# A change to a kernel

A Trainium2 kernel in raw Bass. Each change is traced through the code before it is run; then its result is given, and at the end why.

## The inputs

From the reference program:

~~~python
D_MODEL = 2048
BATCH = 1
SEQ = 512
DEPTH = 1
DEC_BATCH = 8
DEC_SEQ = 8
PAST_LEN = 2048
PAGE_SIZE = 128
D_MIX = D_MODEL
W_A = D_MIX // 2
W_B = D_MIX - W_A
HD_A = 128
H_A = W_A // HD_A
CHUNK = 128
H_B = 8
DV_B = W_B // H_B
DH_B = DV_B // 2
D_IN = 2 * W_A + 3 * W_B
D_FF = (11 * D_MODEL) // 4
CONV_W = 3
Q_BLOCK = 128
EPS = 1e-6
SPARE_NUM = 5
SPARE_DEN = 4
kernel_name = 'hymba_gmlp_diffattn_convffn_step'
_drawn_inputs = setup_inputs
def setup_inputs(seed: int = 0) -> dict:
    key = jax.random.key(seed)
    ks = jax.random.split(key, 26)
    n_pages = PAST_LEN // PAGE_SIZE
    n_phys = (DEC_BATCH * n_pages * SPARE_NUM) // SPARE_DEN
    f32 = jnp.float32
    nrm = lambda k, shape, s: jax.random.normal(k, shape, f32) * s
    gain = lambda k, n: 1.0 + 0.05 * jax.random.normal(k, (DEPTH, n), f32)
    perm = jax.random.permutation(ks[5], n_phys)[:DEC_BATCH * n_pages]
    return {
        'x_prompt': nrm(ks[0], (BATCH, SEQ, D_MODEL), 1.0),
        'x_sample': nrm(ks[1], (DEC_BATCH, DEC_SEQ, D_MODEL), 1.0),
        'cache_k': nrm(ks[2], (DEPTH, n_phys, PAGE_SIZE, H_B, DV_B), 1.0),
        'cache_v': nrm(ks[3], (DEPTH, n_phys, PAGE_SIZE, H_B, DV_B), 1.0),
        'state_conv': nrm(ks[4], (DEPTH, DEC_BATCH, CONV_W - 1, 2 * D_FF), 1.0),
        'page_table': perm.reshape(DEC_BATCH, n_pages).astype(jnp.int32),
        'g_pre_mix': gain(ks[6], D_MODEL),
        'w_in': nrm(ks[7], (DEPTH, D_MODEL, D_IN), D_MODEL ** -0.5),
        'g_v_a': 1.0 + 0.05 * jax.random.normal(ks[8], (DEPTH, H_A, HD_A), f32),
        'w_s': nrm(ks[9], (DEPTH, H_A, CHUNK, CHUNK), CHUNK ** -0.5),
        'b_s': 1.0 + 0.1 * jax.random.normal(ks[10], (DEPTH, H_A, CHUNK), f32),
        'lam_q1': nrm(ks[11], (DEPTH, DH_B), 0.1),
        'lam_k1': nrm(ks[12], (DEPTH, DH_B), 0.1),
        'lam_q2': nrm(ks[13], (DEPTH, DH_B), 0.1),
        'lam_k2': nrm(ks[14], (DEPTH, DH_B), 0.1),
        'g_subln': gain(ks[15], DV_B),
        'w_out': nrm(ks[16], (DEPTH, D_MIX, D_MODEL), D_MIX ** -0.5),
        'g_post_mix': gain(ks[17], D_MODEL),
        'g_pre_ffn': gain(ks[18], D_MODEL),
        'w_up': nrm(ks[19], (DEPTH, D_MODEL, 2 * D_FF), D_MODEL ** -0.5),
        'w_conv': nrm(ks[20], (DEPTH, CONV_W, 2 * D_FF), CONV_W ** -0.5),
        'b_conv': nrm(ks[21], (DEPTH, 2 * D_FF), 0.02),
        'w_down': nrm(ks[22], (DEPTH, D_FF, D_MODEL), D_FF ** -0.5),
        'g_post_ffn': gain(ks[23], D_MODEL),
    }
def setup_inputs(seed=0):
    import zlib
    import numpy as np
    out = dict(_drawn_inputs(seed))
    spreads = {}
    factors = {'b_conv': 3.502}
    for name, (base, spread) in spreads.items():
        noise = np.random.default_rng([zlib.crc32(name.encode()), seed]).standard_normal(out[name].shape)
        drawn = base * np.exp(spread * noise) if base else spread * noise
        out[name] = __import__('jax').numpy.asarray(drawn.astype(out[name].dtype))
    for name, factor in factors.items():
        out[name] = (out[name] * factor).astype(out[name].dtype)
    return out
~~~

## The kernel

This version passes the check below. Parts that the changes do not touch are left out, as marked.

~~~python
import numpy as np
import concourse.bass as bass
from concourse import mybir
P = 128
ALU = mybir.AluOpType
ACT = mybir.ActivationFunctionType
AX = mybir.AxisListType
F32 = mybir.dt.float32
F32R = mybir.dt.float32r
I32 = mybir.dt.int32
D = 2048
SEQ = 512
DB, DT = 8, 8
NS = DB * DT
T = SEQ + NS
TH = T // 2
KD = D // P
# ... lines 18 to 23 left out
KF = FF // P
GRP = 4
ROUNDS = KF // GRP
# ... lines 27 to 30 left out
UNIT = 1024
# ... lines 32 to 36 left out
OPS = 7
SLOTS = 3
A11, A12, A21, A22 = range(4)
O_A11, O_S1, O_S3, O_S2, O_A12, O_A22, O_S4 = range(OPS)
B12 = OPS
# ... lines 42 to 44 left out
FIRST_USE = ((0, A11), (0, A12), (0, A21), (0, A22), (1, A11), (1, A21), (1, A12), (1, A22))
U_END = U_FFN + 2 * KD
U_WIDE = U_OUT + 6
HM = KD // 2
MID0, LAST0 = 4, 7
MP = GRP // 2 * (LAST0 - MID0)
MW = MP * P
N_FIRST = HM * MID0
N_MID = OPS * HM
LAST_PARTS = ((0, 7), (7, 10), (10, 13), (13, 16))
IN_UNITS = 4 * (IN1 - IN0)
UNITS = U_FFN + 2 * 2 * KF + KF * KD // 8 + IN_UNITS
IN_N = IN1 - IN0
IN_OPS = OPS * IN_N
UP0 = 2
UP_RING = 4 + OPS * (KF - UP0)
UP_OPS = IN_OPS + 4 + UP_RING
PLAIN = (A11, A21, A12, A22)
# ... lines 63 to 86 left out
def seq(n, o):
    return 4 + OPS * (n - UP0) + ops_of(n).index(o)
# ... lines 89 to 92 left out
FIRST_ORDER = [(mm, r) for mm in range(HM) for r in range(MID0)]
LAST_ORDER = ([(0, mm, r) for r in range(LAST0, ROUNDS) for mm in range(2)]
              + [(0, mm, r) for mm in range(2, HM) for r in range(LAST0, ROUNDS)]
              + [(1, mm, r) for mm in range(HM) for r in range(LAST0, ROUNDS)])
DN_RAW = (A21, A11, A22, A12)
MID_AT = UP_OPS + N_FIRST
LAST_AT = MID_AT + N_MID
def mid_order(m):
    return EDGE_ORDER if m == HM - 1 else OP_ORDER
def mid_at(m, o):
    return MID_AT + OPS * m + mid_order(m).index(o)
def last_slot(k):
    return (k + KD - 7) % KD
def in_order(n):
    return EDGE_ORDER if n == IN0 else OP_ORDER
def in_seq(n, o):
    return OPS * (n - IN0) + in_order(n).index(o)
def ring(at_):
    return (at_ - IN_OPS - 4) % SLOTS
def first_last(mm):
    return UP_OPS + GRP * mm + GRP - 1
def last_last(half, mm):
    return LAST_AT + max(p for p, (a, b, _) in enumerate(LAST_ORDER) if (a, b) == (half, mm))
def down_unit(r, mm):
    return U_FFN + 4 + 24 * r + 16 + mm - (4 if r == ROUNDS - 1 else 0)
# ... lines 118 to 126 left out
def build(nc, xT, wstream, kpages, vpages, state, ptab, consts, lams, wsT, wblk, bs,
# ... lines 128 to 136 left out
    def sb(name, shape, dt=F32, at=None):
# ... lines 138 to 146 left out
        return nc.alloc_sbuf_tensor_at(name, shape, dt, offset=off)
    xh_at = top[0]
    xh = sb("xh", [P, KD, T], F32R)
    xl = sb("xl", [P, KD, T], F32R)
    wraw = sb("wraw", [P, RAW, UNIT])
    wh = sb("wh", [P, HL, UNIT], F32R)
    wl = sb("wl", [P, HL, UNIT], F32R)
# ... lines 154 to 166 left out
    t_hi = nc.alloc_sbuf_tensor_at("t_hi", [P, 4, HK, TH], F32R, offset=free0)
    t_sums = nc.alloc_sbuf_tensor_at("t_sums", [P, 4, HK, TH], F32, offset=a[0])
# ... lines 169 to 180 left out
    sq0 = nc.alloc_sbuf_tensor_at("sq0", [P, 2, 2, T], F32, offset=a[0] - 4 * T * 4)
    acc0 = nc.alloc_sbuf_tensor_at("acc0", [P, 2, T], F32, offset=a[0] + 2 * T * 4)
# ... lines 183 to 224 left out
    xo = nc.alloc_sbuf_tensor_at("xo", [P, 2, 2, KD, TH], F32R, offset=xh_at)
    places = [xh_at + q * 2 * HK * TH * 4 for q in range(4)] + [free0 + q * 2 * HK * TH * 4 for q in range(3)]
    ro = [places[q] for q in (0, 2, 3, 4, 1, 5, 6, 5)]
    reg = [nc.alloc_sbuf_tensor_at(f"reg{o}", [P, 2, HK, TH], F32R, offset=ro[o]) for o in range(OPS + 1)]
    raw_of = {o: nc.alloc_sbuf_tensor_at(f"opraw{o}", [P, HK, TH], F32, offset=ro[o] + HK * TH * 4)
              for o in (O_S1, O_S3, O_S2, O_A22)}
    w_at = xh_at + 2 * KD * T * 4
    def unit_at(name, q, dt):
        return nc.alloc_sbuf_tensor_at(name, [P, UNIT], dt, offset=w_at + q * UNIT * 4)
# ... lines 234 to 239 stand in the diff
    ia = [unit_at(f"ia{q}", (0, 6, 1, 2)[q], F32) for q in range(4)]
    ih = [unit_at(f"ih{q}", 3 + q, F32R) for q in range(SLOTS)]
    il = [unit_at(f"il{q}", 7 + q, F32R) for q in range(SLOTS)]
    assert RAW + 2 * HL == 10 and OPS % SLOTS == 1
# ... lines 244 to 251 left out
    wmore = sb("wmore", [P, 2, UNIT], at=d)
    assert d[1] <= mix_at and max(ro) + 2 * HK * TH * 4 <= mix_at
    early = nc.alloc_sbuf_tensor_at("early", [P, H - 1, T], F32, offset=free0)
    assert (H - 1) * T <= PSLOTS // 2 * H * P
    mix = nc.alloc_sbuf_tensor_at("mix", [P, KD, T], F32, offset=mix_at)
    f = [mix_at, 0]
    p1 = [nc.alloc_sbuf_tensor_at(f"p1_{i}", [P, TH], F32, offset=R_at + i * TH * 4) for i in range(2)]
# ... lines 259 to 267 left out
    y = nc.alloc_sbuf_tensor_at("y", [P, KD, T], F32, offset=free0)
    g = [free0 + KD * T * 4, 0]
    gq = nc.alloc_sbuf_tensor_at("gq", [P, 8, MP, TH], F32R, offset=g[0])
# ... lines 271 to 314 left out
    u_hi, u_lo, u_sum, u_used = (sem(x) for x in ("unit_hi", "unit_lo", "unit_sum", "unit_used"))
# ... lines 316 to 323 left out
    gd_landed = m_landed
    g_hi, g_lo = sem("g_hi"), sem("g_lo")
# ... lines 326 to 328 left out
    v, sc, pl, te, sy = nc.vector, nc.scalar, nc.gpsimd, nc.tensor, nc.sync
# ... lines 330 to 338 left out
    def w_split_hi(base, c, per=0, j=0):
# ... lines 340 to 342 left out
        sc.activation(wh[:, c % HL, :], wraw[:, c % RAW, :], ACT.Copy).then_inc(w_hi, 1)
# ... lines 344 to 347 left out
    def unit_mm(bank, base, c, hi, lo, k0, nk, first, last, col=0, per=0, j=0, k_sem=None):
# ... lines 349 to 362 left out
    def tile_mm(bank, base, c, per=0, j=0, k_sem=None):
        unit_mm(bank, base, c, xh, xl, 0, 8, True, False, per=per, j=j, k_sem=k_sem).then_inc(w_used, 1)
        unit_mm(bank, base, c + 1, xh, xl, 8, 8, False, True, per=per, j=j, k_sem=k_sem).then_inc(w_used, 1)
# ... lines 366 to 393 left out
    def view(half_k, half_t, k0, k1):
        return mix[:, HK * half_k + k0:HK * half_k + k1, TH * half_t:TH * (half_t + 1)]
    MID_SRC = {O_A11: A11, O_S1: A21, O_S3: A11, O_S2: A11, O_A12: A12, O_A22: A22, O_S4: A12}
# ... lines 397 to 399 left out
    def staged_at(o):
        j = 3 * STAGED.index(o)
        return [t[:, j:j + 3, :].rearrange("p k n -> p (k n)") for t in (xl, xh)]
    def mid_form(o, i):
# ... lines 404 to 407 left out
        return xl[:, k, cols], xh[:, k, cols]
# ... lines 409 to 437 left out
    def _(sp):
# ... lines 439 to 443 left out
        for q, (k0, k1) in enumerate(X_PARTS):
            sp.dma_start(xraw[:, k0:k1, :], xT[:, k0:k1, :]).then_inc(x_landed[q], 16)
# ... lines 446 to 471 left out
        in_load(IN0, A11)
        sp.wait_ge(w_lo, 8)
        in_load(IN0, A21)
        sp.wait_ge(w_used, 5)
        in_load(IN0, A22)
        in_load(IN0, A12)
        qk_store(0)
        for n in range(IN0, IN1):
            if n + 1 < IN1:
                sp.wait_ge(u_lo, in_seq(n, O_S1) + 1)
                in_load(n + 1, A21)
# ... lines 483 to 489 left out
            if n + 1 < IN1:
                sp.wait_ge(u_sum, 4 * (n - IN0) + 4)
                in_load(n + 1, A11)
                sp.wait_ge(u_lo, in_seq(n, O_A22) + 1)
                in_load(n + 1, A22)
                sp.wait_ge(u_lo, in_seq(n, O_S4) + 1)
                in_load(n + 1, A12)
# ... lines 497 to 500 left out
        sp.wait_ge(u_sum, 4 * (IN1 - IN0))
# ... lines 502 to 553 left out
        def raw_part(t, k0, k1, n0, n1):
            return xo[:, t, 1, k0:k1, n0:n1].bitcast(F32)
# ... lines 556 to 581 left out
        def up_load(p, role):
            u = row_of(up_unit(p, role))
            raw = ua if p else za
            sp.dma_start(raw[role][:], wstream[u * P:(u + 1) * P, :]).then_inc(u_landed[role], 16)
        sp.wait_ge(w_lo, U_END - 3)
        up_load(0, A11)
        sp.wait_ge(w_lo, U_END - 2)
        up_load(0, A12)
        sp.wait_ge(w_used, U_END - 3)
        up_load(0, A21)
        sp.wait_ge(w_used, U_END - 1)
        up_load(0, A22)
        sp.wait_ge(w_used, U_END)
        sp.wait_ge(u_hi, IN_OPS + 3)
        up_load(1, A11)
        up_load(1, A21)
# ... lines 598 to 600 left out
        up_load(1, A12)
        up_load(1, A22)
# ... lines 603 to 605 left out
        for role in PLAIN:
# ... lines 607 to 611 left out
        for n in range(UP0, KF):
            if n + 1 < KF:
                sp.wait_ge(u_lo, at(n, O_S1) + 1)
                up_load(n + 1, A21)
            g_store(n - 1 if n > UP0 else 0)
            if n + 1 < KF:
                sp.wait_ge(u_sum, 4 * IN_N + 4 * (n - UP0 + 1))
                up_load(n + 1, A11)
                sp.wait_ge(u_lo, at(n, O_A22) + 1)
                up_load(n + 1, A22)
                sp.wait_ge(u_lo, at(n, O_S4) + 1)
                up_load(n + 1, A12)
            if n == UP0:
                g_store(1)
        def g_load(r):
            sp.dma_start(xh[:, GRP * r:GRP * r + GRP, :].bitcast(F32), g_d[GRP * r:GRP * r + GRP].rearrange("k p n -> p k n")
                         ).then_inc(gd_landed[r], 16)
        def last_g_load(i):
            k0, k1 = LAST_PARTS[i]
            sp.dma_start(xh[:, last_slot(k0):last_slot(k0) + k1 - k0, :].bitcast(F32),
                         g_d[GRP * LAST0 + k0:GRP * LAST0 + k1].rearrange("k p n -> p k n")).then_inc(gd_landed[i], 16)
        def unit_load(q, r, mm):
            u = row_of(down_unit(r, mm))
            sp.dma_start(ua[DN_RAW[q % 4]][:], wstream[u * P:(u + 1) * P, :]).then_inc(u_landed[DN_RAW[q % 4]], 16)
        def first_unit_load(q):
            if q >= 4:
                sp.wait_ge(u_lo, UP_OPS + q - 3)
            elif DN_RAW[q] == A11:
                sp.wait_ge(u_sum, 4 * IN_N + 4 * (KF - UP0))
            else:
                sp.wait_ge(u_lo, at(KF - 1, {A21: O_S1, A22: O_A22, A12: O_S4}[DN_RAW[q]]) + 1)
            mm, r = FIRST_ORDER[q]
            unit_load(q, r, mm)
# ... lines 645 to 651 stand in the diff
                sp.wait_ge(u_lo, LAST_AT + p_ - 3)
            elif DN_RAW[p_] == A11:
                sp.wait_ge(u_sum, 4 * IN_N + 4 * (KF - UP0) + 4 * HM)
            else:
                sp.wait_ge(u_lo, mid_at(HM - 1, {A21: O_S1, A22: O_A22, A12: O_S4}[DN_RAW[p_]]) + 1)
            _, mm, r = LAST_ORDER[p_]
            unit_load(p_, r, mm)
# ... lines 659 to 667 left out
            for i, ap in enumerate(staged_at(o)):
                sp.dma_start(ap.bitcast(F32), form_d[STAGED.index(o), i]).then_inc(form_landed[STAGED.index(o)], 16)
        sp.wait_ge(g_stored[1], 16 * 8)
        sp.wait_ge(g_stored[0], 16 * 8)
        first_unit_load(0)
# ... lines 673 to 688 stand in the diff
        for c_ in range(2):
            for half in range(2):
                quarter_load(2 * c_ + half, c_, half)
        for q in range(7, N_FIRST):
            first_unit_load(q)
            if q == 14:
# ... lines 695 to 701 stand in the diff
            sp.wait_ge(u_lo, MID_AT - 3 + q)
            mid_load(0, role)
        sp.wait_ge(form_stored, 16 + 96)
        for q, o in enumerate(STAGED):
            sp.wait_ge(u_used, MID_AT - 3 + q)
            form_load(o)
# ... lines 708 to 717 stand in the diff
            mid_load(m + 1, A12)
        last_unit_load(0)
        sp.wait_ge(u_used, mid_at(HM - 1, O_A12) + 1)
        last_g_load(1)
        for p_ in range(1, 4):
            last_unit_load(p_)
        sp.wait_ge(u_used, mid_at(HM - 1, O_A22) + 1)
        last_g_load(2)
        sp.wait_ge(u_used, LAST_AT)
# ... lines 727 to 731 left out
        for p_ in range(4, len(LAST_ORDER)):
# ... lines 733 to 743 left out
    def _(act):
        def first_split_hi(u):
            act.wait_ge(w_landed[u % RAW], 16 * (u // RAW + 1))
            sc.activation(wh[:, u, :], wraw[:, u % RAW, :], ACT.Copy).then_inc(w_hi, 1)
        first_split_hi(0)
        act.wait_ge(c_landed, 16)
        def x_squares(k0, k1):
            for k in range(k0, k1):
# ... lines 752 to 755 left out
        def x_scale(k0, k1):
            for k in range(k0, k1):
                act.wait_ge(x_lo, k + 1)
                sc.activation(xraw[:, k, :], xraw[:, k, :], ACT.Copy, scale=cs[:, C_PRE + k:C_PRE + k + 1]
                              ).then_inc(x_scaled, 1)
        for q, (k0, k1) in enumerate(X_PARTS):
            act.wait_ge(x_landed[q], 16)
            for k in range(k0, k1):
                sc.activation(xh[:, k, :], xraw[:, k, :], ACT.Copy, scale=cs[:, C_PRE + k:C_PRE + k + 1]
# ... lines 765 to 781 left out
        def in_hi(n, o):
            q = in_seq(n, o)
            i = n - IN0
            if o == O_A11:
                act.wait_ge(u_landed[A11], 16 * i + 16)
            elif o == O_A12:
                act.wait_ge(u_landed[A12], 16 * i + 16)
            elif o == O_A22:
                act.wait_ge(u_landed[A22], 16 * i + 16)
            else:
                act.wait_ge(u_sum, 4 * i + {O_S3: 1, O_S1: 2, O_S2: 3, O_S4: 4}[o])
            if q < SLOTS:
                act.wait_ge(w_used, U_QK + 6 + q)
            else:
                act.wait_ge(u_used, q - SLOTS + 1)
            src = {O_A11: A11, O_S1: A21, O_S3: A11, O_S2: A11, O_A12: A12, O_A22: A22, O_S4: A12}[o]
            sc.activation(ih[q % SLOTS][:], ia[src][:], ACT.Copy).then_inc(u_hi, 1)
        def t_split_hi(o):
            act.wait_ge(t_sum, 4 if o in (O_S1, O_S3) else 8)
            for c_ in range(2):
                k0, k1 = 4 * c_, 4 * c_ + 4
                sc.activation(t_hi[:, T_FORM[o], k0:k1, :], t_sums[:, T_FORM[o], k0:k1, :], ACT.Copy
                              ).then_inc(t_hid, 1)
        def in_p1(n):
            act.wait_ge(u_used, in_seq(n, O_A11) + 1)
            wait_past(act, u2_done, n - IN0)
            sc.activation(ip1[:], prod(n, O_A11), ACT.Copy).then_inc(p1_done, 1)
        def sample_cols(h):
# ... lines 810 to 813 left out
            for z in range(2):
                o = 2 * DT * t + DT * z
                sc.activation(qst[t][DH * z:DH * z + DH, :, o:o + DT],
                              zt[t][0][DH * z:DH * z + DH, SEQ:T].rearrange("p (b n) -> p b n", b=DB),
                              ACT.Copy).then_inc(smp, 1)
            act.wait_ge(k_evac, h + 1)
            sc.activation(kns[:, :, h, :], zt[t][1][:, SEQ:T].rearrange("p (b n) -> p b n", b=DB), ACT.Copy
# ... lines 821 to 847 left out
        for u in range(U_V, U_V + 4):
# ... lines 849 to 851 left out
            else:
                act.wait_ge(u_used, IN_OPS - SLOTS + u - U_V)
            sc.activation(wh[:, u % HL, :], wraw[:, u % RAW, :], ACT.Copy).then_inc(w_hi, 1)
        for c in range(4):
            w_split_hi(U_V, c)
        def batch(j, first=False, last=False):
            wait_past(act, s["spv_ready"], j)
            def copy_scores(g_):
                act.wait_ge(pg_used, 2 * PAGES * j + 4 * g_ + 4)
                sc.activation(S[:, SEQ * g_:SEQ * (g_ + 1)], pb[:, 2 + g_ % 2, :], ACT.Copy
# ... lines 862 to 901 left out
            sc.activation(vaT[:], vg[:], ACT.Copy, scale=cs[:, bass.ds(C_VA + j, 1)]).then_inc(s["va_gained"], 1)
# ... lines 903 to 936 left out
        def mix_hi(t, k):
# ... lines 938 to 943 left out
            if k == KD - 1:
                act.wait_ge(s["b_done"], H)
                n = TH if t == 0 else SEQ - TH
                ins = sc.activation(xo[:, t, 0, k, 0:n], po[:, TH * t:TH * t + n], ACT.Copy)
                if t:
                    act.wait_ge(s["bs_done"], DB)
                    ins = sc.activation(xo[:, t, 0, k, n:TH], bsmp[:, H - 1, :], ACT.Copy)
            else:
                ins = sc.activation(xo[:, t, 0, k, :], mix_raw(t, k), ACT.Copy)
            ins.then_inc(m_hi, 1)
        def out_hi(u):
            act.wait_ge(*out_landed(u))
            act.wait_ge(w_used, u - 3)
            sc.activation(wh[:, u % HL, :], out_raw(u), ACT.Copy).then_inc(w_hi, 1)
# ... lines 958 to 963 left out
        def out_copy(t, m):
            act.wait_ge(c_landed, 16)
            sc.activation(mix_half(t, m), out_bank(t, m), ACT.Copy, scale=cs[:, C_POST + m:C_POST + m + 1]
# ... lines 967 to 980 left out
        def fill_hi(o):
            i = FORMS.index(o)
            for c_ in range(2):
                k0, k1 = 4 * c_, 4 * c_ + 4
                if o in (O_A11, O_A12, B12, O_S4):
                    act.wait_ge(f_scaled, HK * i + k1)
                    src = view(*{O_A11: (0, 0), O_A12: (1, 0), B12: (0, 1), O_S4: (1, 1)}[o], k0, k1)
                else:
                    act.wait_ge(f_raw, 2 * (i - 4) + c_ + 1)
                    src = raw_of[o][:, k0:k1, :]
                sc.activation(reg[o][:, 0, k0:k1, :], src, ACT.Copy).then_inc(f_hi, 1)
        def first_hi(q, role):
            act.wait_ge(u_landed[role], 16 * IN_N + 16)
            act.wait_ge(w_used, U_END + (-3, -2, -2, -1)[role])
            sc.activation(zh[role][:], za[role][:], ACT.Copy).then_inc(u_hi, 1)
# ... lines 996 to 1031 left out
        first_hi(3, A22)
# ... lines 1033 to 1037 left out
        def unit_hi(n, o):
            q = seq(n, o)
            if o == O_A11:
                act.wait_ge(u_landed[A11], 16 * IN_N + 16 * n + 16)
            elif o == O_A12:
                act.wait_ge(u_landed[A12], 16 * IN_N + 16 * n + 16)
            elif o == O_A22:
                act.wait_ge(u_landed[A22], 16 * IN_N + 16 * n + 16)
            else:
                act.wait_ge(u_sum, 4 * IN_N + 4 * (n - UP0) + {O_S3: 1, O_S1: 2, O_S2: 3, O_S4: 4}[o])
            act.wait_ge(u_used, IN_OPS + 4 + q - SLOTS + 1)
            src = {O_A11: A11, O_S1: A21, O_S3: A11, O_S2: A11, O_A12: A12, O_A22: A22, O_S4: A12}[o]
            sc.activation(uh[q % SLOTS][:], ua[src][:], ACT.Copy).then_inc(u_hi, 1)
        def plain_hi(role):
# ... lines 1052 to 1054 left out
            sc.activation(uh[q % SLOTS][:], ua[role][:], ACT.Copy).then_inc(u_hi, 1)
        def c11(n):
            if n:
                act.wait_ge(u_used, (at(n, O_A12) if n >= UP0 else plain_at(A12)) + 1)
# ... lines 1059 to 1065 left out
            sc.activation(ubs[n % 2][0][:, 2:2 + TH], prod(n, O_A12), ACT.Copy).then_inc(c11_done, 1)
# ... lines 1067 to 1081 left out
        def p1_copy(n):
# ... lines 1083 to 1086 left out
            sc.activation(p1[n % 2][:], prod(n, O_A11), ACT.Copy).then_inc(p1_done, 1)
# ... lines 1088 to 1090 left out
        plain_hi(A11)
        plain_hi(A21)
        fill_hi(O_S1)
        plain_hi(A12)
        fill_hi(O_S3)
        plain_hi(A22)
        fill_hi(O_S2)
        fill_hi(O_A22)
        o_ = ops_of(UP0)
# ... lines 1100 to 1132 left out
        def ring_hi(at_, raw):
            act.wait_ge(u_used, at_ - SLOTS + 1)
            n_ = raw.shape[-1]
            sc.activation(uh[ring(at_)][:, 0:n_], raw, ACT.Copy).then_inc(u_hi, 1)
        def first_hi_(q):
            role = DN_RAW[q % 4]
            act.wait_ge(u_landed[role], 16 * (IN_N + KF + q // 4 + 1))
            ring_hi(UP_OPS + q, ua[role][:])
        def mid_hi(m, o):
            if o in (O_A11, O_A12, O_A22):
# ... lines 1143 to 1149 stand in the diff
            ring_hi(LAST_AT + p_, ua[role][:])
# ... lines 1151 to 1177 stand in the diff
                quarter_hi(2, 4)
                quarter_hi(3, 5)
            if q == 16:
                act.wait_ge(g_sum, 8 + 4)
                quarter_hi(2, 5)
            if q == 18:
                quarter_hi(0, 6)
                quarter_hi(4, 7)
            if q == 25:
                act.wait_ge(form_stored, 16 + 96)
                quarter_hi(1, 5)
                quarter_hi(3, 2)
# ... lines 1190 to 1197 stand in the diff
        last_hi(2)
        last_g_hi(2)
        last_g_hi(3)
        last_hi(3)
        def y_square(half, k):
            act.wait_ge(dn_done, KD + KD * half + k + 1)
            wait_past(act, y_acc, X_ADDS + (KD - 1) * half + k - 1)
            if k < 2:
                act.wait_ge(u_used, LAST_AT)
            cols = slice(TH * half, TH * (half + 1))
            sc.activation(sql[:, k % 2, cols], y[:, k, cols], ACT.Square).then_inc(y_sq, 1)
# ... lines 1209 to 1215 stand in the diff
                if half and mm == 0:
                    root(0, 0, 6)
                for k in range(2 * mm, 2 * mm + 2):
                    y_square(half, k)
        root(1, 2, 7)
    @block.gpsimd
    def _(pool):
# ... lines 1223 to 1297 left out
        def ring_lo(at_, q):
            pool.wait_ge(u_hi, at_ + 1)
            pl.tensor_tensor(ul[ring(at_)][:], ua[DN_RAW[q % 4]][:], uh[ring(at_)][:].bitcast(F32),
                             ALU.subtract).then_inc(u_lo, 1)
        pool.wait_ge(u_lo, UP_OPS)
        for q in range(N_FIRST):
# ... lines 1304 to 1307 left out
        pool.wait_ge(u_lo, LAST_AT)
        for p_ in range(len(LAST_ORDER)):
            ring_lo(LAST_AT + p_, p_)
    @block.vector
    def _(dve):
# ... lines 1313 to 1315 left out
        def add_x_squares(k0, k1):
            for k in range(k0, k1):
# ... lines 1318 to 1320 left out
        for q, (k0, k1) in enumerate(X_PARTS):
            dve.wait_ge(x_landed[q], 16)
            for k in range(k0, k1):
                dve.wait_ge(x_hi, k + 1)
                v.scalar_tensor_tensor(out=xl[:, k, :], in0=xraw[:, k, :], scalar=cs[:, C_PRE + k:C_PRE + k + 1],
                                       in1=xh[:, k, :].bitcast(F32), op0=ALU.mult, op1=ALU.subtract
# ... lines 1327 to 1376 left out
        def in_lo(n, o):
            q = in_seq(n, o)
            dve.wait_ge(u_hi, q + 1)
            src = {O_A11: A11, O_S1: A21, O_S3: A11, O_S2: A11, O_A12: A12, O_A22: A22, O_S4: A12}[o]
            v.tensor_tensor(il[q % SLOTS][:], ia[src][:], ih[q % SLOTS][:].bitcast(F32),
                            ALU.subtract).then_inc(u_lo, 1)
        def in_s3(n):
            dve.wait_ge(u_landed[A21], 16 * (n - IN0) + 16)
            dve.wait_ge(u_lo, in_seq(n, O_A11) + 1)
            v.tensor_tensor(ia[A11][:], ia[A11][:], ia[A21][:], ALU.subtract).then_inc(u_sum, 1)
        def in_s1(n):
            dve.wait_ge(u_landed[A22], 16 * (n - IN0) + 16)
            dve.wait_ge(u_sum, 4 * (n - IN0) + 1)
            v.tensor_tensor(ia[A21][:], ia[A21][:], ia[A22][:], ALU.add).then_inc(u_sum, 1)
        def in_s2(n):
            dve.wait_ge(u_lo, in_seq(n, O_S3) + 1)
            v.tensor_tensor(ia[A11][:], ia[A22][:], ia[A11][:], ALU.subtract).then_inc(u_sum, 1)
        def in_s4(n):
            dve.wait_ge(u_sum, 4 * (n - IN0) + 3)
            dve.wait_ge(u_lo, in_seq(n, O_A12) + 1)
            v.tensor_tensor(ia[A12][:], ia[A12][:], ia[A11][:], ALU.subtract).then_inc(u_sum, 1)
# ... lines 1398 to 1676 left out
        def fill_sum(o, c_):
            k0, k1 = 4 * c_, 4 * c_ + 4
# ... lines 1679 to 1683 left out
            elif o == O_S3:
                ins = v.tensor_tensor(out, view(1, 1, k0, k1), view(0, 1, k0, k1), ALU.subtract)
            elif o == O_S2:
                dve.wait_ge(f_raw, 3 + c_)
                ins = v.tensor_tensor(out, raw_of[O_S3][:, k0:k1, :], view(0, 0, k0, k1), ALU.add)
            else:
                dve.wait_ge(f_raw, 5 + c_)
                dve.wait_ge(u_used, plain_at(A21) + 1)
                ins = v.tensor_tensor(out, view(1, 0, k0, k1), raw_of[O_S2][:, k0:k1, :], ALU.subtract)
            ins.then_inc(f_raw, 1)
        def fill_lo(o, c_):
            i = FORMS.index(o)
            k0, k1 = 4 * c_, 4 * c_ + 4
# ... lines 1697 to 1701 left out
            if o in (O_A11, O_A12, B12, O_S4):
                src = view(*{O_A11: (0, 0), O_A12: (1, 0), B12: (0, 1), O_S4: (1, 1)}[o], k0, k1)
            else:
                src = raw_of[o][:, k0:k1, :]
            v.tensor_tensor(reg[o][:, 1, k0:k1, :], src, reg[o][:, 0, k0:k1, :].bitcast(F32),
                            ALU.subtract).then_inc(f_lo, 1)
        def first_lo(q, role):
            dve.wait_ge(u_hi, IN_OPS + q + 1)
# ... lines 1710 to 1744 left out
        for k in range(0, KD, 2):
            h_two(1, k)
            if k == 2:
                first_lo(3, A22)
# ... lines 1749 to 1757 left out
        def unit_lo(n, o):
            q = seq(n, o)
            dve.wait_ge(u_hi, at(n, o) + 1)
            src = {O_A11: A11, O_S1: A21, O_S3: A11, O_S2: A11, O_A12: A12, O_A22: A22, O_S4: A12}[o]
            v.tensor_tensor(ul[q % SLOTS][:], ua[src][:], uh[q % SLOTS][:].bitcast(F32),
                            ALU.subtract).then_inc(u_lo, 1)
        def sum_s3(n):
            dve.wait_ge(u_landed[A21], 16 * IN_N + 16 * n + 16)
            dve.wait_ge(u_lo, at(n, O_A11) + 1)
            v.tensor_tensor(ua[A11][:], ua[A11][:], ua[A21][:], ALU.subtract).then_inc(u_sum, 1)
        def sum_s1(n):
            dve.wait_ge(u_landed[A22], 16 * IN_N + 16 * n + 16)
            dve.wait_ge(u_sum, 4 * IN_N + 4 * (n - UP0) + 1)
            v.tensor_tensor(ua[A21][:], ua[A21][:], ua[A22][:], ALU.add).then_inc(u_sum, 1)
        def sum_s2(n):
            dve.wait_ge(u_lo, at(n, O_S3) + 1)
            v.tensor_tensor(ua[A11][:], ua[A22][:], ua[A11][:], ALU.subtract).then_inc(u_sum, 1)
        def sum_s4(n):
            dve.wait_ge(u_sum, 4 * IN_N + 4 * (n - UP0) + 3)
            dve.wait_ge(u_lo, at(n, O_A12) + 1)
            v.tensor_tensor(ua[A12][:], ua[A12][:], ua[A11][:], ALU.subtract).then_inc(u_sum, 1)
# ... lines 1779 to 1788 left out
        def second_half(n, t, base_, prod_):
            to = ubs[n % 2][t]
            v.tensor_tensor(to[:, 2 + TH:2 + SEQ], base_[:, 0:SEQ - TH], prod_[:, 0:SEQ - TH], ALU.add)
            return v.tensor_tensor(smp_new(to), by_seq(base_[:, SEQ - TH:TH]), by_seq(prod_[:, SEQ - TH:TH]),
# ... lines 1793 to 1819 left out
        def plain_lo(role):
            q = PLAIN.index(role)
            dve.wait_ge(u_hi, plain_at(role) + 1)
            v.tensor_tensor(ul[q % SLOTS][:], ua[role][:], uh[q % SLOTS][:].bitcast(F32), ALU.subtract).then_inc(u_lo, 1)
        def plain_out(t):
            dve.wait_ge(u_used, plain_at(A22) + 1)
# ... lines 1826 to 1842 left out
        plain_lo(A11)
        plain_lo(A21)
        forms(fill_sum, O_S1, O_S3, O_S2)
        forms(fill_lo, O_S1)
        plain_lo(A12)
        forms(fill_lo, O_S3)
        plain_lo(A22)
# ... lines 1850 to 1856 left out
        o_ = ops_of(UP0)
# ... lines 1858 to 1899 left out
            unit_lo(n, o_[5])
            sums_u(n)
            sum_c22(n)
            unit_lo(n, o_[6])
# ... lines 1904 to 1915 stand in the diff
                            ).then_inc(g_lo, 1)
        def quarter_sum(to, a_, b_, op):
            v.tensor_tensor(flat(gq_raw[:, to]), flat(gq_raw[:, a_]), flat(gq_raw[:, b_]), op).then_inc(g_sum, 1)
        for k in range(KD):
# ... lines 1920 to 1936 left out
                dve.wait_ge(u_used, first_last(m // 2) + 1)
            else:
                dve.wait_ge(dn_ready, m // 2 + 1)
            v.tensor_copy(halves(y[:, m, :]), tile_out(2 * (m % 4))).then_inc(dn_done, 1)
# ... lines 1941 to 1967 stand in the diff
            dve.wait_ge(u_used, mid_at(m, O_A11) + 1)
            if m == 0:
                dve.wait_ge(dn_done, KD)
            v.tensor_tensor(y_at(m, 0, 0), y_at(m, 0, 0), prod(m, O_A11), ALU.add).then_inc(p1_done, 1)
        def y_p5(m):
            dve.wait_ge(u_used, mid_at(m, O_S1) + 1)
            v.tensor_tensor(y_at(m, 1, 1), y_at(m, 1, 1), prod(m, O_S1), ALU.add).then_inc(c22_done, 1)
        def y_p7(m):
            dve.wait_ge(u_used, mid_at(m, O_S3) + 1)
            dve.wait_ge(c22_done, IN_N + KF + m + 1)
            v.tensor_tensor(y_at(m, 1, 1), y_at(m, 1, 1), prod(m, O_S3), ALU.add).then_inc(u3_done, 1)
        def y_u(m):
            dve.wait_ge(u_used, mid_at(m, O_S2) + 1)
# ... lines 1981 to 1984 left out
        def y_p2(m):
            dve.wait_ge(u_used, mid_at(m, O_A12) + 1)
            dve.wait_ge(p1_done, IN_N + KF - UP0 + m + 1)
            v.tensor_tensor(y_at(m, 0, 0), y_at(m, 0, 0), prod(m, O_S2), ALU.add).then_inc(c11_done, 1)
        def y_p4(m):
            dve.wait_ge(u_used, mid_at(m, O_A22) + 1)
            dve.wait_ge(u2_done, IN_N + KF - UP0 + m + 1)
            v.tensor_tensor(y_at(m, 1, 0), y_at(m, 1, 0), prod(m, O_A22), ALU.add).then_inc(c21_done, 1)
        def y_p3(m):
            dve.wait_ge(u_used, mid_at(m, O_S4) + 1)
            dve.wait_ge(u2_done, IN_N + KF - UP0 + m + 1)
            v.tensor_tensor(y_at(m, 0, 1), y_at(m, 0, 1), prod(m, O_S4), ALU.add).then_inc(c12_done, 1)
        def last_sum(half, m):
            if m % 2:
                dve.wait_ge(u_used, last_last(half, m // 2) + 1)
# ... lines 2000 to 2013 left out
                v.scalar_tensor_tensor(out=y[:, q, cols], in0=y[:, q, cols], scalar=cs[:, C_LAST + q:C_LAST + q + 1],
                                       in1=hres[:, q, cols], op0=ALU.mult, op1=ALU.add).then_inc(y_done, 1)
        for m in range(KD):
            first_sum(m)
# ... lines 2018 to 2024 stand in the diff
                dve.wait_ge(g_sum, 8 + 2)
# ... lines 2026 to 2049 stand in the diff
            if m < HM - 1:
                mid_s2(m)
            y_p1(m)
            mid_lo(m, o_[3])
            if m == HM - 1:
                mid_s2(m)
            y_p5(m)
            mid_lo(m, o_[4])
            mid_s4(m)
            y_p7(m)
# ... lines 2060 to 2071 stand in the diff
            for m in range(KD):
                if m:
                    add_squares(half, m - 1)
                last_sum(half, m)
                if half and m == 2:
# ... lines 2077 to 2083 left out
    def _(pe):
# ... lines 2085 to 2094 left out
        unit_mm(4, U_QK, 4, xh, xl, 0, 8, True, False).then_inc(w_used, 1)
        sum_squares(6, (x_acc, X_ADDS, acc0[:, 0, :]), (x_acc, X_ADDS, acc0[:, 1, :]))
        unit_mm(4, U_QK, 5, xh, xl, 8, 8, False, True).then_inc(w_used, 1)
        pe.wait_ge(sq_root, 1)
        tile_mm(6, U_QK, 6)
        def in_op(n, o):
# ... lines 2101 to 2130 left out
            out, h_, l_ = prod(n, o), ih[q % SLOTS], il[q % SLOTS]
            opens, again = o in (O_A11, O_S1, O_S3, O_S2), o in (O_A12, O_A22, O_S4)
            for k in range(HK):
# ... lines 2134 to 2139 left out
                else:
                    kk, half = {O_A11: (k, 0), O_A12: (HK + k, 0), O_S4: (HK + k, 1)}[o]
                    xhk, xlk = xh[:, kk, TH * half:TH * (half + 1)], xl[:, kk, TH * half:TH * (half + 1)]
# ... lines 2143 to 2163 left out
        unit_mm(4, U_V, 0, xh, xl, 0, 8, True, False).then_inc(w_used, 1)
        unit_mm(4, U_V, 1, xh, xl, 8, 8, False, True).then_inc(w_used, 1)
# ... lines 2166 to 2170 left out
        def batch(j):
            def half_unit(n):
                m = unit_mm(0, U_HEADS, n // 2, xh, xl, 4 * n % KD, 4, n % 4 == 0, n % 4 == 3,
# ... lines 2174 to 2389 left out
        for role in (A11, A21, A12, A22):
# ... lines 2391 to 2438 left out
        for role in PLAIN:
# ... lines 2440 to 2443 left out
        def first_unit(q, mm, r):
            at_ = UP_OPS + q
            pe.wait_ge(u_lo, at_ + 1)
            for a in range(2):
# ... lines 2448 to 2450 left out
                for kk in range(GRP):
                    k = GRP * r + kk
                    if mm == 0 and a == 0:
                        pe.wait_ge(g_lo, k + 1)
# ... lines 2455 to 2464 left out
        def mid_op(m_, o):
            at_ = mid_at(m_, o)
            pe.wait_ge(u_lo, at_ + 1)
            two_back = IN_N + KF + m_ - 1
            if o == O_A11:
# ... lines 2470 to 2473 left out
                if m_ == 0:
                    pe.wait_ge(g_lo, KD + OPS)
# ... lines 2476 to 2492 left out
            b_ = bank(m_, {O_S2: O_A11, O_A12: O_S2}.get(o, o))
# ... lines 2494 to 2502 left out
        def last_unit(p_, half, mm, r):
            at_ = LAST_AT + p_
            pe.wait_ge(u_lo, at_ + 1)
            for a in range(2):
# ... lines 2507 to 2515 left out
                for kk in range(GRP):
                    k = GRP * (r - LAST0) + kk
                    if half == 0 and mm == 0 and a == 0:
                        pe.wait_ge(g_lo, KD + OPS + k + 1)
# ... lines 2520 to 2529 left out
        for q, (mm, r) in enumerate(FIRST_ORDER):
# ... lines 2531 to 2538 left out
        for p_, (half, mm, r) in enumerate(LAST_ORDER):
# ... lines 2540 to 2614 left out
~~~

## The check

Each version is built for the chip and then run in the instruction-level simulator with its race detector on. The run must end, and the outputs must be finite and agree with the reference within bounds. A version can fail by a data race, a semaphore race, a deadlock, NaN or inf, wrong values, a read of memory that it has not written, or a refusal by the build. The simulator fills memory that was never written with NaN and refuses most reads of bytes that still belong to an earlier tile.

## Change 1, to the kernel above

~~~diff
--- before.py
+++ after.py
@@ -234,6 +234,13 @@
     ua = [unit_at(f"ua{q}", (5, 7, 9, 6)[q], F32) for q in range(4)]
     uh = [unit_at(f"uh{q}", (0, 1, 4)[q], F32R) for q in range(SLOTS)]
     ul = [unit_at(f"ul{q}", (2, 3, 8)[q], F32R) for q in range(SLOTS)]
+    spare = nc.alloc_sbuf_tensor_at("spare", [P, 3, UNIT], F32, offset=w_at + 5 * UNIT * 4)
+    def thirds(ap):
+        return ap[:, 0:MW].rearrange("p (a n) -> p a n", n=2 * P)
+    def mid_raw(m, role):
+        if role == A11 and m in (2, 4, 6):
+            return spare[:, :, MW:UNIT]
+        return thirds(ua[role])
     za = [unit_at(f"za{q}", (0, 1, 6, 4)[q], F32) for q in range(4)]
     zh = [unit_at(f"zh{q}", (2, 3, 7, 8)[q], F32R) for q in range(4)]
     zl = [unit_at(f"zl{q}", (0, 1, 6, 4)[q], F32R) for q in range(4)]
@@ -645,7 +652,7 @@
         def mid_load(m, role):
             u = row_of(down_unit(MID0, m))
             rows = wstream[u * P:(u + 24 * (LAST0 - MID0)) * P, 2 * P * role:2 * P * (role + 1)]
-            sp.dma_start(ua[role][:, 0:MW].rearrange("p (a n) -> p a n", n=2 * P),
+            sp.dma_start(mid_raw(m, role),
                          rows.rearrange("(a b p) n -> b p a n", b=24, p=P)[0]).then_inc(u_landed[role], 16)
         def last_unit_load(p_):
             if p_ >= 4:
@@ -673,16 +680,16 @@
         sp.wait_ge(u_used, at(KF - 1, O_A11) + 1)
         for r in range(2):
             g_load(r)
+        first_unit_load(1)
         sp.wait_ge(u_used, at(KF - 1, O_A12) + 1)
         for r in range(2, 4):
             g_load(r)
-        for q in range(1, 4):
+            first_unit_load(r)
+        for q in range(4, 7):
             first_unit_load(q)
         g_store(KF - 1)
         sp.wait_ge(hist_cp, 2 * KF)
         sp.dma_start(hist_out, hs[:]).then_inc(hist_stored, 16)
-        for q in range(4, 7):
-            first_unit_load(q)
         sp.wait_ge(g_stored[0], 16 * KF // 2)
         sp.wait_ge(g_stored[1], 16 * KF // 2)
         sp.wait_ge(hist_stored, 16)
@@ -695,7 +702,7 @@
                 sp.wait_ge(g_lo, KD + 2)
                 form_store(O_A12, 4, 6)
                 form_store(O_S4, 5, 7)
-            if q == 20:
+            if q == 23:
                 sp.wait_ge(g_lo, KD + 3)
                 form_store(O_A22, 5, 2)
         for q, role in enumerate(DN_RAW):
@@ -708,10 +715,15 @@
         sp.wait_ge(u_used, MID_AT)
         last_g_load(0)
         for m in range(HM - 1):
+            if m:
+                sp.wait_ge(u_sum, 4 * IN_N + 4 * (KF - UP0) + 4 * m)
+                sp.wait_ge(u_hi, mid_at(m, O_A11) + 1)
+                mid_load(m + 1, A11)
             sp.wait_ge(u_lo, mid_at(m, O_S1) + 1)
             mid_load(m + 1, A21)
-            sp.wait_ge(u_sum, 4 * IN_N + 4 * (KF - UP0) + 4 * m + 4)
-            mid_load(m + 1, A11)
+            if not m:
+                sp.wait_ge(u_sum, 4 * IN_N + 4 * (KF - UP0) + 4)
+                mid_load(1, A11)
             sp.wait_ge(u_lo, mid_at(m, O_A22) + 1)
             mid_load(m + 1, A22)
             sp.wait_ge(u_lo, mid_at(m, O_S4) + 1)
@@ -1143,7 +1155,9 @@
                 act.wait_ge(u_landed[{O_A11: A11, O_A12: A12, O_A22: A22}[o]], 16 * (IN_N + KF + HM + m + 1))
             else:
                 act.wait_ge(u_sum, 4 * IN_N + 4 * (KF - UP0) + 4 * m + {O_S3: 1, O_S1: 2, O_S2: 3, O_S4: 4}[o])
-            ring_hi(mid_at(m, o), ua[MID_SRC[o]][:, 0:MW])
+            at_ = mid_at(m, o)
+            act.wait_ge(u_used, at_ - SLOTS + 1)
+            sc.activation(thirds(uh[ring(at_)]), mid_raw(m, MID_SRC[o]), ACT.Copy).then_inc(u_hi, 1)
         def last_hi(p_):
             role = DN_RAW[p_ % 4]
             act.wait_ge(u_landed[role], 16 * (IN_N + KF + 2 * HM + p_ // 4 + 1))
@@ -1151,27 +1165,29 @@
         def g_split_hi(k):
             act.wait_ge(gd_landed[k // GRP], (16, 48, 0, 0)[k // GRP] + 16)
             sc.activation(xl[:, k, :], xh[:, k, :].bitcast(F32), ACT.Copy).then_inc(g_hi, 1)
+        def last_k_hi(k):
+            sc.activation(xl[:, last_slot(k), :], xh[:, last_slot(k), :].bitcast(F32), ACT.Copy).then_inc(g_hi, 1)
         def last_g_hi(i):
-            k0, k1 = LAST_PARTS[i]
             act.wait_ge(gd_landed[i], (16, 48, 0, 0)[i] + 32)
-            for k in range(k0, k1):
-                sc.activation(xl[:, last_slot(k), :], xh[:, last_slot(k), :].bitcast(F32), ACT.Copy).then_inc(g_hi, 1)
+            for k in range(*LAST_PARTS[i]):
+                last_k_hi(k)
         def quarter_hi(raw, to):
             sc.activation(flat(gq[:, to]), flat(gq_raw[:, raw]), ACT.Copy).then_inc(g_hi, 1)
+        first_hi_(0)
         act.wait_ge(u_used, at(KF - 1, O_S1) + 1)
         for k in range(KD):
             if k == HK:
                 act.wait_ge(u_used, at(KF - 1, O_S3) + 1)
             g_split_hi(k)
-            if k in (5, 7):
-                first_hi_((k - 5) // 2)
+            if k in (7, 11):
+                first_hi_((k - 3) // 4)
             if k == 5:
                 c11(KF - 1)
         conv_tap2(KF - 1, 1)
         conv_tap2(KF - 1, 0)
-        first_hi_(2)
+        first_hi_(3)
         gelu(KF - 1)
-        for q in range(3, N_FIRST):
+        for q in range(4, N_FIRST):
             first_hi_(q)
             if q == 8:
                 act.wait_ge(quarter_landed, 32 + 128)
@@ -1190,8 +1206,10 @@
         for m in range(HM):
             for i, o in enumerate(mid_order(m)):
                 mid_hi(m, o)
-                if m == 2 and i == 3:
-                    last_g_hi(0)
+                if m and i == 3:
+                    if m == 1:
+                        act.wait_ge(gd_landed[0], 48)
+                    last_k_hi(m - 1)
         last_hi(0)
         last_g_hi(1)
         last_hi(1)
@@ -1209,7 +1227,8 @@
         done = 4
         for half in range(2):
             for mm in range(HM):
-                upto = min(last_last(half, mm) - LAST_AT + 5, len(LAST_ORDER))
+                ahead = 5 if half or mm > 1 else 3
+                upto = min(last_last(half, mm) - LAST_AT + ahead, len(LAST_ORDER))
                 for p_ in range(done, upto):
                     last_hi(p_)
                 done = upto
@@ -1904,12 +1923,14 @@
         def g_split_lo(k):
             dve.wait_ge(g_hi, k + 1)
             v.tensor_tensor(xh[:, k, :], xh[:, k, :].bitcast(F32), xl[:, k, :].bitcast(F32), ALU.subtract).then_inc(g_lo, 1)
+        def last_k_lo(k):
+            z = last_slot(k)
+            dve.wait_ge(g_hi, KD + OPS + k + 1)
+            v.tensor_tensor(xh[:, z, :], xh[:, z, :].bitcast(F32), xl[:, z, :].bitcast(F32), ALU.subtract
+                            ).then_inc(g_lo, 1)
         def last_g_lo(i):
             for k in range(*LAST_PARTS[i]):
-                z = last_slot(k)
-                dve.wait_ge(g_hi, KD + OPS + k + 1)
-                v.tensor_tensor(xh[:, z, :], xh[:, z, :].bitcast(F32), xl[:, z, :].bitcast(F32), ALU.subtract
-                                ).then_inc(g_lo, 1)
+                last_k_lo(k)
         def quarter_lo(n_, raw, hi_, to):
             dve.wait_ge(g_hi, KD + n_ + 1)
             v.tensor_tensor(flat(gq[:, to]), flat(gq_raw[:, raw]), flat(gq[:, hi_]).bitcast(F32), ALU.subtract
@@ -1941,27 +1962,27 @@
         def mid_lo(m, o):
             z = ring(mid_at(m, o))
             dve.wait_ge(u_hi, mid_at(m, o) + 1)
-            v.tensor_tensor(ul[z][:, 0:MW], ua[MID_SRC[o]][:, 0:MW], uh[z][:, 0:MW].bitcast(F32), ALU.subtract
+            v.tensor_tensor(thirds(ul[z]), mid_raw(m, MID_SRC[o]), thirds(uh[z]).bitcast(F32), ALU.subtract
                             ).then_inc(u_lo, 1)
-        def raw_sum(to, a_, b_, op):
-            v.tensor_tensor(ua[to][:, 0:MW], ua[a_][:, 0:MW], ua[b_][:, 0:MW], op).then_inc(u_sum, 1)
+        def raw_sum(m, to, a_, b_, op):
+            v.tensor_tensor(mid_raw(m, to), mid_raw(m, a_), mid_raw(m, b_), op).then_inc(u_sum, 1)
         def sums_of(m):
             return 4 * IN_N + 4 * (KF - UP0) + 4 * m
         def mid_s3(m):
             dve.wait_ge(u_landed[A21], 16 * (IN_N + KF + HM + m + 1))
             dve.wait_ge(u_lo, mid_at(m, O_A11) + 1)
-            raw_sum(A11, A11, A21, ALU.subtract)
+            raw_sum(m, A11, A11, A21, ALU.subtract)
         def mid_s1(m):
             dve.wait_ge(u_landed[A22], 16 * (IN_N + KF + HM + m + 1))
             dve.wait_ge(u_sum, sums_of(m) + 1)
-            raw_sum(A21, A21, A22, ALU.add)
+            raw_sum(m, A21, A21, A22, ALU.add)
         def mid_s2(m):
             dve.wait_ge(u_lo, mid_at(m, O_S3) + 1)
-            raw_sum(A11, A22, A11, ALU.subtract)
+            raw_sum(m, A11, A22, A11, ALU.subtract)
         def mid_s4(m):
             dve.wait_ge(u_sum, sums_of(m) + 3)
             dve.wait_ge(u_lo, mid_at(m, O_A12) + 1)
-            raw_sum(A12, A12, A11, ALU.subtract)
+            raw_sum(m, A12, A12, A11, ALU.subtract)
         def y_at(m, row, half):
             return y[:, 2 * m + row, TH * half:TH * (half + 1)]
         def y_p1(m):
@@ -2018,7 +2039,6 @@
             if m == 3:
                 quarter_lo(0, 2, 4, 6)
                 quarter_lo(1, 3, 5, 7)
-            if m == 6:
                 dve.wait_ge(form_stored, 16 + 64)
                 quarter_sum(4, 1, 0, ALU.subtract)
                 quarter_sum(1, 3, 1, ALU.subtract)
@@ -2026,24 +2046,30 @@
                 quarter_sum(3, 1, 0, ALU.add)
                 dve.wait_ge(g_sum, 8 + 3)
                 quarter_sum(2, 2, 3, ALU.subtract)
+            if m == 6:
+                quarter_lo(2, 2, 5, 2)
             if m == 8:
-                quarter_lo(2, 2, 5, 2)
-            if m == 10:
                 quarter_lo(3, 0, 6, 0)
                 quarter_lo(4, 4, 7, 4)
-            if m == 13:
+            if m == 11:
                 quarter_lo(5, 1, 5, 1)
                 quarter_lo(6, 3, 2, 3)
-        dve.wait_ge(u_lo, MID_AT)
+            if m == 13:
+                dve.wait_ge(u_lo, MID_AT)
+                mid_lo(0, mid_order(0)[0])
+                mid_s3(0)
+                mid_s1(0)
+            if m == 14:
+                mid_lo(0, mid_order(0)[1])
         for m in range(HM):
             o_ = mid_order(m)
-            mid_lo(m, o_[0])
-            mid_s3(m)
-            mid_s1(m)
             if m:
+                mid_lo(m, o_[0])
+                mid_s3(m)
+                mid_s1(m)
                 y_p2(m - 1)
                 y_p4(m - 1)
-            mid_lo(m, o_[1])
+                mid_lo(m, o_[1])
             if m:
                 y_p3(m - 1)
             mid_lo(m, o_[2])
@@ -2060,12 +2086,12 @@
             mid_lo(m, o_[5])
             y_u(m)
             mid_lo(m, o_[6])
-            if m == 3:
-                last_g_lo(0)
+            if m:
+                last_k_lo(m - 1)
         y_p2(HM - 1)
-        last_g_lo(1)
         y_p4(HM - 1)
         y_p3(HM - 1)
+        last_g_lo(1)
         last_g_lo(2)
         last_g_lo(3)
         for half in range(2):
~~~

### Trace

1. Hunks in order.
 - Buffers: adds `spare` (columns 768..1023 of units 5, 6, 7), `thirds`, `mid_raw`.
 - SP: `mid_load` writes `mid_raw`; `first_unit_load(1..6)` move ahead of `g_store(KF-1)`; the third form store moves from q 20 to 23; the A11 load for m+1 moves earlier when m > 0.
 - ACT: `mid_hi` uses 3x256 views; `first_hi_(0..3)` move earlier; `last_k_hi` is spread over m=1..7; lookahead 3 for mm=0 and mm=1 of half 0.
 - DVE: `last_k_lo` is spread likewise; sums take m; the quarter work moves to m=3, 6, 8, 11; the first mid ops move to m=13, 14; `last_g_lo(1)` moves later.

2. Constants: KF=44, ROUNDS=11, HM=8, MP=6, MW=768, N_FIRST=32. `ua` units are A11=5, A12=7, A21=9, A22=6. `spare[:, :, MW:UNIT]` is [P,3,256], the tails of A11, A22 and A12. `thirds` is [P,3,256] over columns 0..767. The DMA source is [p,3,256], and every ACT and DVE operand of mid has that shape. Dim 0 remains the partition, and no row overruns. The shapes are legal.

3. Who else uses the tails? First units are 1024 wide. Their last readers are ACT, then Pool in `ring_lo`. The first spare load is `mid_load(2, A11)` in trip m=1, after `u_sum` >= base+4. DVE's sums of m=0 follow `dve.wait_ge(u_lo, MID_AT)`, so all 32 Pool reads are complete. Mid loads of A22 and A12 write columns 0..767 only, which are disjoint bytes. At the far end, `last_unit_load(1)` waits for all sums of m=7; loads 2 and 3 wait for `u_lo` of m=7. Spare's last use is m=6. Closed.

4. Does the early A11 load overwrite live data? m=0 loads 1 into unit 5 after all four sums of m=0. m=1 loads 2 into spare. m=2 loads 3 into unit 5, used before by m=1: `u_sum` >= base+8 means m=1's S4 sum has read A11. That sum waits `u_lo` of A12, and S2's low part (position 3) precedes position 4 on DVE, itself behind S2's high part. m=3 loads 4 into spare, last used by 2. m=6 loads 7 into unit 5, last used by 5. The alternation holds.

5. Could two A11 loads share `u_landed[A11]` in flight? `sp.wait_ge(u_hi, mid_at(m, O_A11) + 1)` follows ACT's wait for load m, so load m is complete before m+1 is issued. This meets the Trainium skill's warning (DMA page) that two DMAs in flight on one semaphore can satisfy a wait early. Is there a circle? ACT's A11 of m needs only load m and `u_used`; SP issued load m in the preceding trip. No circle.

6. `mid_hi` no longer calls `ring_hi`. The dropped wait is restated as `act.wait_ge(u_used, at_ - SLOTS + 1)`, with the same ring slot. Bytes 0..767 of `uh` and `ul` are written as before.

7. SP at the start of down. Load 1 needs the sums of n=43, load 2 `u_lo` of A22, load 3 `u_lo` of S4, all in DVE's up loop. Load 4 waits `u_lo` UP_OPS+1, load 5 +2, load 6 +3. ACT issues q=0 before the g loop, q=1 at k=7, q=2 at k=11, since (11-3)//4=2. Up to k=11 ACT needs g_load 0..2, all issued before load 2. `first_hi_(0)` needs load 0, which SP issues before `g_load(0)`, and `u_used` UP_OPS-2, five ops of n=43. q=2 needs `u_used` UP_OPS; `c11(KF-1)` has run at k=5. No printed circle.

8. `first_hi_(3)` now precedes `gelu(KF-1)` and waits `u_used` UP_OPS+1, so the first down unit must finish first. It needs `g_lo` 1..4 and `u_lo`. A circle would arise only if DVE waited for that gelu before `g_split_lo(3)`. DVE lines 1920 to 1936 are left out; nothing printed makes that wait. The place stays open but unsupported as a fault.

9. Quarters. At m=3 DVE makes `quarter_lo` 0 and 1 (`g_lo` KD+2), then waits `form_stored` 80. SP stores them at q=14, whose load needs `u_lo` UP_OPS+11, so high parts through q=10 and PE units through q=7. m=0..3 are already evacuated, so PE may run on through q=15. SP reaches the store and DVE is released. `quarter_sum(4, ...)` overwrites slot 4 after its store. Raw 2 and 3 are overwritten after `quarter_lo` has read them and after ACT's `g_hi`.

10. m=6: `quarter_lo(2, 2, 5, 2)` needs ACT at q=16, whose `g_sum` 12 comes from m=3; high part 16 needs PE through q=13, already used. SP at q=23 waits `g_lo` KD+3, made at m=6. m=8 needs ACT q=18, which needs units through q=15. m=11 needs ACT q=25, which waits `form_stored` 112 from SP q=23 and units through q=22; the sum at m=11 already implies q<=23. The order KD+1..KD+7 is unchanged. Closed.

11. m=13: `u_lo` MID_AT needs high part 31, so units through q=28. Tile mm=7 takes the banks of m=10, 11, evacuated. `mid_lo(0, A11)` then needs `mid_load(0, A11)`, waiting only `u_lo` MID_AT-2, and `u_used` MID_AT-2. At m=14 the second op needs units through q=30, reachable. The loop skips these calls for m=0, so none runs twice. The sums keep S3, S1 before S2, S4.

12. Last parts: k=m-1 for m=1..7 gives k=0..6, slots 9..15, exactly `LAST_PARTS[0]`. ACT waits `gd_landed[0]` 48, the old (16+32). Counts KD+OPS+k+1 stay in order, and parts 1..3 follow with k=7 on. `xl` slots 9..15 are written in m=1 rather than m=2. The DMA into the paired `xh` slots was already allowed at `u_used` MID_AT, so mid does not use those pairs; staged forms take slots 0..8 if three forms are staged. `last_g_lo(1)` now follows `y_p4` and `y_p3`, which wait only on PE mid ops and prior sums.

13. Lookahead. Half 0: mm=0 ends at p=6, upto 9; mm=1 ends at p=7, upto 10; mm=2 ends at 11, upto 16. Each `y_square` needs units through 6, 7, 11, whose high parts are already issued. High part 9 needs units through 6. `done` grows steadily and half 1 reaches the end. Closed.

14. Weighing: no fault is established. The riskiest new access is the spare load, closed by `sp.wait_ge(u_sum, ...+ 4 * m)` with `u_hi` of A11. The remaining doubt is step 8's unseen DVE order, a possible deadlock only. The forecast is a pass.

Verdict before the run: it passes the check (chance of passing: 83 in 100).

### Result

The version passed the check. It also gave the right result on a Trainium2 chip.

## Why change 1 passed

A near version failed with a semaphore race:

~~~text
SemaphoreRace: Activation (I-6423) waits for semaphore $215 unit_landed0 >= 1008, which can be met by SP (I-2758) (incremented it to 1008) and also by SP (I-2764) (incremented it to 1024): on hardware the wait may pass after either.
~~~

From that version to this one:

~~~diff
--- before.py
+++ after.py
@@ -718,4 +718,5 @@
             if m:
                 sp.wait_ge(u_sum, 4 * IN_N + 4 * (KF - UP0) + 4 * m)
+                sp.wait_ge(u_hi, mid_at(m, O_A11) + 1)
                 mid_load(m + 1, A11)
             sp.wait_ge(u_lo, mid_at(m, O_S1) + 1)
~~~

The riskiest place was the A11 load that SP now issues one set ahead. Earlier, the load for m+1 waited for all four sums of m. The first of them follows `dve.wait_ge(u_lo, mid_at(m, O_A11) + 1)`, so ACT had already seen load m land.

For m of 1 and above the new wait, `4 * m`, covers only the sums of m-1. It makes the destination free, because `mid_raw` alternates `spare` with unit 5. It says nothing about load m, which increments the same `u_landed[A11]`.

The line `sp.wait_ge(u_hi, mid_at(m, O_A11) + 1)` says that: ACT's A11 copy of m is done, and that copy comes after its wait on load m.

The near version lacks only this line. Its message has ACT waiting for `unit_landed0 >= 1008`, reachable by increments to 1008 and to 1024: likely load m (I-2758) and load m+1 (I-2764). 1008 is 16 x 63, so `IN_N + m` is 10 there.

The deciding rule is in the message and in the Trainium skill's DMA page: two DMAs in flight on one semaphore can satisfy a wait before the first has fully landed. The near version on a chip: not run.

The trace in hindsight. Step 5 decided it: it asked about two A11 loads in flight and closed this with the `u_hi` line, the only line the near version lacks. Steps 3 and 4 rightly closed the memory side.

Step 12 is false in "`xl` slots 9..15 are written in m=1 rather than m=2". Only slot 9 is written in m=1; `last_k_hi(m - 1)` writes one slot per trip, so slots 9 to 15 fall in m=1 to 7. The verdict does not depend on it.

Step 1 is false on two moves. `first_unit_load(1)` to `first_unit_load(3)` already stood ahead of `g_store(KF - 1)`, so only loads 4 to 6 pass it, and `first_hi_(1)` stays at k = 7. In step 6, 0..767 are fp32 columns, not bytes. The verdict depends on none of these.

Step 8 rested on left-out DVE lines, and step 12 on the unprinted `STAGED`. The run ended without a race, which settles step 8's possible deadlock and the staged-slot overlap for the simulator; the correct chip result is separate evidence.

To carry over. To check when a DMA load is moved earlier by giving it a second buffer: its completion semaphore as well as the buffer. If the previous load increments the same one, and its consumer waits for that load's count and not for the total of both, the new load needs a wait showing that the previous load's consumer has passed its own wait, or that the previous load has fully landed.
